# A chain of sequence mixers and feed-forward layers over 512 tokens

A Trainium2 kernel in Tile, and a series of changes to it. Each change is traced through the code, then its result is given.

The kernel passes a residual of eight [128, 512] tiles through a chain of mixers and feed-forward layers, each with its own SBUF and PSUM pools, and `mm3` builds a product from high and low parts. In nsa, a loop of 32 steps runs over four groups, four query blocks and two branches. `weights` makes the gated softmax weights of a step in a tile of tag "P", and `product` transposes them on TensorE and multiplies them with the values. The loop calls `weights` one step ahead of `product`, and loads the next group at (qb, br) == (1, 1). Tile derives the waits from the accesses to each tile and gives out slots by tag.

## The inputs

The reference program's inputs, by name, type and shape:

~~~text
x: float32 [1, 512, 1024]
even_norm_pre: float32 [1, 1024]
even_norm_post: float32 [1, 1024]
even_w_in: float32 [1, 1024, 6144]
rg_conv_w: float32 [1, 4, 1024]
rg_conv_b: float32 [1, 1024]
rg_gate_w: float32 [1, 2, 2, 8, 128, 128]
rg_gate_b: float32 [1, 2, 2, 8, 128]
rg_lambda: float32 [1, 2, 1024]
sc_conv_w: float32 [1, 3, 1024]
even_w_out: float32 [1, 2048, 1024]
odd_norm_pre: float32 [1, 1024]
odd_norm_post: float32 [1, 1024]
odd_w_in: float32 [1, 1024, 3104]
gla_w_gate_lr: float32 [1, 2, 16, 512]
gla_b_gate: float32 [1, 2, 512]
gla_norm_g: float32 [1, 256]
odd_w_out: float32 [1, 1024, 1024]
ffn1_norm_2: float32 [2, 1024]
ffn1_w_in_2: float32 [2, 1024, 5632]
ffn1_w_out_2: float32 [2, 2816, 1024]
mix_norm_2: float32 [2, 1024]
ffn2_norm_2: float32 [2, 1024]
ffn2_w_in_2: float32 [2, 1024, 5632]
ffn2_w_out_2: float32 [2, 2816, 1024]
sb_w_qkv_2: float32 [1, 1024, 3072]
sb_w_out_2: float32 [1, 1024, 1024]
kv_norm_2: float32 [1024]
nsa_w_kv_2: float32 [1024, 1536]
nsa_k_norm_2: float32 [3, 64]
cmp_pos_k_2: float32 [32, 64]
cmp_pos_v_2: float32 [32, 64]
cmp_k_w1_2: float32 [2048, 256]
cmp_k_w2_2: float32 [256, 64]
cmp_v_w1_2: float32 [2048, 256]
cmp_v_w2_2: float32 [256, 64]
nsa_w_in_2: float32 [1, 1024, 1072]
nsa_q_norm_2: float32 [1, 64]
nsa_w_out_2: float32 [1, 1024, 1024]
~~~

## The kernel

This version passes the check below. Parts that the changes do not touch are left out, as marked.

~~~python
from contextlib import ExitStack
import numpy as np
import concourse.bass as bass
import concourse.tile as tile
from concourse import mybir
F32 = mybir.dt.float32
F32R = mybir.dt.float32r
AF = mybir.ActivationFunctionType
OP = mybir.AluOpType
AX = mybir.AxisListType
PSUM = bass.MemoryType.PSUM
T = 512
WS = 2
FULL = slice(None)
HALVES = [slice(0, 256), slice(256, 512)]
EPS = 1e-6
NEG = -1e30
_COLS = [
    ("even_pre", 8), ("even_post", 8), ("odd_pre", 8), ("odd_post", 8),
    ("ffn1_0", 8), ("ffn1_1", 8), ("mix_0", 8), ("mix_1", 8), ("ffn2_0", 8), ("ffn2_1", 8), ("kv", 8),
    ("conv_w", 32), ("conv_b", 8), ("sc_w", 24), ("gate_b", 32), ("lam", 16), ("b_gate", 8),
    ("pos_k", 16), ("pos_v", 16),
]
COL = {}
# ... lines 25 to 28 left out
NCOL = _n
_CC = [("ident", 128), ("one", 2), ("eps", 2), ("half", 2)]
_CG = [("low", 128), ("upp", 128), ("reset", 512)]
_CS = [("tri", 128), ("neg", 128), ("past", 128)]
_CN = [("causal", 512), ("cos", 32), ("sin", 32), ("ccos", 8), ("csin", 8), ("cmask", 128), ("anyv", 4), ("bmask", 4)]
def _offsets(cols):
    o, n = {}, 0
    for k, w in cols:
        o[k] = (n, w)
        n += w
    return o, n
class Table:
    def __init__(self, t, cols):
        self.t, (self.o, self.n) = t, _offsets(cols)
    def __getitem__(self, k):
        n, w = self.o[k]
        return self.t[:, n:n + w]
class Kernel:
    def __init__(self, tc, A, start=None, stop=None):
        self.tc, self.nc, self.A, self.start, self.stop = tc, tc.nc, A, start, stop
    def tmp(self, w=512, dt=F32, name="tmp"):
        return self.tp.tile([128, w], dt, tag="tmp" if dt == F32 else "tmpr", name=name)
    def wload(self, src, n=2048):
        nc = self.nc
        ws = self.sb.tile([128, n], F32, tag="ws", name="ws")
        wh = self.sb.tile([128, n], F32R, tag="wh", name="wh")
        wl = self.sb.tile([128, n], F32R, tag="wl", name="wl")
# ... lines 56 to 62 left out
    def mm3(self, ps, L, R, start, stop):
        mm = self.nc.tensor.matmul
        mm(ps, L[0], R[0], start=start, stop=False)
        mm(ps, L[0], R[1], start=False, stop=False)
        mm(ps, L[1], R[0], start=False, stop=stop)
    def hilo(self, src, hi, lo):
        self.nc.scalar.activation(hi, src, AF.Copy)
        self.nc.vector.tensor_tensor(lo, src, hi.bitcast(F32), OP.subtract)
    def proj(self, w, x, width=256, nk=8, ms=None):
        wh, wl = w
        ms = range(width // 128) if ms is None else ms
        out = [self.pj.tile([128, T], F32, tag="pj", name="pj") for _ in ms]
        for ps, m in zip(out, ms):
            for k in range(nk):
                s = slice(k * width + m * 128, k * width + m * 128 + 128)
                self.mm3(ps, (wh[:, s], wl[:, s]), (x[0][:, k, :], x[1][:, k, :]), k == 0, k == nk - 1)
        return out
    def proj_t(self, w, x, tt):
        wh, wl = w
        ps = self.pj.tile([128, 256], F32, tag="pj", name="pjt")
        s = slice(tt * 128, tt * 128 + 128)
        for k in range(8):
            c = slice(k * 256, k * 256 + 256)
            self.mm3(ps, (x[0][:, k, s], x[1][:, k, s]), (wh[:, c], wl[:, c]), k == 0, k == 7)
        return ps
    def sq_acc(self, N, src, m, s=FULL):
        nc = self.nc
        if m == 0:
            if s.start in (None, 0):
                N["acc"] = self.sb.tile([128, T], F32, tag="acc", name="acc")
            nc.scalar.activation(N["acc"][:, s], src, AF.Square)
        else:
            q = self.sb.tile([128, T], F32, tag="sq", name="sq")
            nc.scalar.activation(q[:, s], src, AF.Square)
            nc.gpsimd.tensor_tensor(N["acc"][:, s], N["acc"][:, s], q[:, s], OP.add)
    def rstd(self, N, s=FULL):
        nc = self.nc
        if s.start in (None, 0):
            N["R"] = self.sb.tile([128, T], F32, tag="R", name="R")
# ... lines 102 to 104 left out
        ps = self.pss.tile([128, T], F32, tag="ss", name="ss")[:, s]
# ... lines 106 to 111 left out
    def newton(self, ms, y, t, table=True):
        nc = self.nc
        if table:
            nc.scalar.activation(y, ms, AF.Abs_reciprocal_sqrt)
        else:
            nc.scalar.activation(y, ms, AF.Ln)
            nc.scalar.activation(y, y, AF.Exp, scale=-0.5)
        nc.vector.tensor_tensor(t, ms, y, OP.mult)
        nc.vector.tensor_tensor(t, t, y, OP.mult)
        nc.vector.tensor_scalar(t, t, -0.5, 1.5, op0=OP.mult, op1=OP.add)
    def r_tok(self, R):
        nc = self.nc
        ps = self.pss.tile([128, 4, 128], F32, tag="ss", name="rt")
        for j in range(4):
            nc.tensor.transpose(ps[:, j, :], R[:, 128 * j:128 * j + 128], self.ident)
        r = self.sb.tile([128, 4], F32, tag="rtok", name="rtok")
        nc.vector.tensor_copy(r, ps[:, :, 0])
        return r
    def xg_new(self):
        return (self.sb.tile([128, 8, T], F32R, tag="xh", name="xh"),
                self.sb.tile([128, 8, T], F32R, tag="xl", name="xl"))
    def xg(self, xg, m, g, s=FULL):
        nc = self.nc
        gc = self.prm[:, COL[g] + m:COL[g] + m + 1]
        nc.scalar.activation(xg[0][:, m, s], self.h[m][:, s], AF.Copy, scale=gc)
        nc.vector.scalar_tensor_tensor(xg[1][:, m, s], self.h[m][:, s], gc, xg[0][:, m, s].bitcast(F32),
                                       op0=OP.mult, op1=OP.subtract)
    def finish(self, m, g, s=FULL):
        if g is None:
            self.nc.sync.dma_start(self.A["out"][:, m, s], self.h[m][:, s])
            return
        if m == 0 and s.start in (None, 0):
            self.xn, self.N = self.xg_new(), {}
        self.xg(self.xn, m, g, s)
        self.sq_acc(self.N, self.h[m][:, s], m, s)
    def post(self, N, x, tag, g, nxt, s):
        nc = self.nc
        for m in range(8):
            gc = self.prm[:, COL[g] + m:COL[g] + m + 1]
            t = self.tp.tile([128, 256], F32, tag=tag, name="xs")
# ... lines 152 to 156 left out
    def out_post(self, chunks, Y, x, tag, g, nxt):
        nc = self.nc
        W, N = [self.wload(c) for c in chunks], {}
        A, B = HALVES
        def out(m, s):
            wh, wl = W[m // 4]
            ps = self.pj.tile([128, T], F32, tag="pj", name="y")
            for k in range(4):
                c = slice(k * 512 + m % 4 * 128, k * 512 + m % 4 * 128 + 128)
                self.mm3(ps[:, s], (wh[:, c], wl[:, c]), [t[:, s] for t in Y[k]], k == 0, k == 3)
            nc.vector.tensor_tensor(self.h[m][:, s], ps[:, s], self.h[m][:, s], OP.add)
            self.sq_acc(N, self.h[m][:, s], m, s)
# ... lines 169 to 179 left out
    def out_part(self, m, w, Y, first):
        wh, wl = w
        ps = self.pj.tile([128, T], F32, tag="pj", name="y")
# ... lines 183 to 189 left out
    def begin(self, ws, x):
        out = [[self.pj.tile([128, T], F32, tag="pj", name="pj") for _ in range(2)] for _ in ws]
# ... lines 192 to 203 left out
    def run(self):
        tc, nc, A = self.tc, self.nc, self.A
        with ExitStack() as stack:
            sb0 = stack.enter_context(tc.tile_pool(name="sb", bufs=1))
            self.dr = stack.enter_context(tc.tile_pool(name="dr", bufs=1, space=bass.MemoryType.DRAM))
# ... lines 209 to 211 left out
            cc = sb0.tile([128, _offsets(_CC)[1]], F32, name="cc")
            self.h = [sb0.tile([128, T], F32, name=f"h{m}") for m in range(8)]
            self.prm = sb0.tile([128, NCOL], F32, name="prm")
# ... lines 215 to 222 left out
            self.ones = sb0.tile([128, 128], F32R, name="ones")
# ... lines 224 to 242 left out
    def even(self):
        tc, nc, A, prm = self.tc, self.nc, self.A, self.prm
        x, N = self.xn, self.N
        def col(k, j):
            return prm[:, COL[k] + j:COL[k] + j + 1]
        with tc.tile_pool(name="ev", bufs=1, reuse_waits="tile") as p0, tc.tile_pool(name="evp", bufs=1, space=PSUM, reuse_waits="tile") as pp:
# ... lines 249 to 251 left out
            def et():
                return p.tile([128, T], F32, tag="et", name="et")
            sm = p.tile([128, 8, 16], F32, tag="sm", name="sm")
# ... lines 255 to 271 left out
            hb = p0.tile([128, 32], F32, name="hb")
            nc.vector.tensor_scalar(hb, prm[:, COL["gate_b"]:COL["gate_b"] + 32], 0.5, None, op0=OP.mult)
            def scaled(ps, dst):
                nc.vector.tensor_tensor(dst, ps, N["R"], OP.mult)
            def conv(pad, n, w, m, bias, out):
                if bias is None:
                    nc.vector.tensor_scalar(out, pad[:, 0:T], col(w, m), None, op0=OP.mult)
                else:
                    nc.vector.tensor_scalar(out, pad[:, 0:T], col(w, m), bias, op0=OP.mult, op1=OP.add)
                for k in range(1, n):
                    nc.vector.scalar_tensor_tensor(out, pad[:, k:k + T], col(w, 8 * k + m), out,
                                                   op0=OP.mult, op1=OP.add)
            def padded(left, n):
                t = p.tile([128, 516], F32, tag="pad", name="pad")
                nc.gpsimd.memset(t[:, 0:left], 0.0)
                nc.gpsimd.memset(t[:, left + T:T + n - 1], 0.0)
                return t
            def gates(c, gw, ua, ur, sz, yh, yl):
                ths, as_, tis = [], [], []
                t2 = p.tile([128, 2, T], F32, tag="e2", name="t2")
                for d in range(2):
                    for i in range(2):
                        ps = self.pj.tile([128, T], F32, tag="g", name="g")
# ... lines 295 to 319 left out
            def silu2(ps):
                z = et()
                scaled(ps, z)
                sz = p.tile([128, T], F32, tag="sz", name="sz")
                nc.scalar.activation(sz, z, AF.Tanh, scale=0.5)
                nc.vector.scalar_tensor_tensor(sz, sz, 1.0, z, op0=OP.add, op1=OP.mult)
                return sz
            Y = gw = None
            for i in range(4):
# ... lines 329 to 331 left out
                Y = [(p.tile([128, T], F32R, tag="yh", name="yh"), p.tile([128, T], F32R, tag="yl", name="yl"))
# ... lines 333 to 336 left out
                for m in range(2):
# ... lines 338 to 340 left out
                    ua = p.tile([128, T], F32, tag="ua", name="ua")
                    c = 2 * i + m
                    conv(pad, 4, "conv_w", c, col("conv_b", c), ua)
                    ur = (p.tile([128, T], F32R, tag="uar", name="uh"), p.tile([128, T], F32R, tag="uar", name="ul"))
# ... lines 345 to 383 left out
            self.resid = self.dr.tile([128, 8, T], F32, name="resid")
            for m in range(8):
                nc.sync.dma_start(self.resid[:, m, :], self.h[m])
    def odd(self):
        tc, nc, A, prm = self.tc, self.nc, self.A, self.prm
        x, N = self.xn, self.N
        with tc.tile_pool(name="od", bufs=1, reuse_waits="tile") as p0, \
                tc.tile_pool(name="odp", bufs=1, space=PSUM, reuse_waits="tile") as pp:
# ... lines 392 to 394 left out
            cg = p0.tile([128, _offsets(_CG)[1]], F32, name="cg")
# ... lines 396 to 398 left out
            def blocks(t):
                return t.rearrange("p (b t) -> p b t", t=128)
            def low_rank():
                wh, wl = self.wload(A["od_lr"], 256)
                ps = ps_.tile([128, T], F32, tag="pj", name="lr")
# ... lines 404 to 408 left out
                lrs = p0.tile([128, T], F32R, name="lrs")
# ... lines 410 to 412 left out
                ws = self.sb.tile([128, 2, T], F32, tag="ws", name="wgs")
# ... lines 414 to 417 left out
                wt = self.sb.tile([128, 2, T], F32R, tag="wh", name="wgh")
                wg = p0.tile([128, 2, T], F32R, name="wg")
# ... lines 420 to 423 left out
            def decay(h, d):
                ps = ps_.tile([128, T], F32, tag="z", name="z")
# ... lines 426 to 436 left out
                sm = p.tile([128, 3, 4], F32, tag="sm", name="sm")
# ... lines 438 to 445 left out
            def scaled(q, k, e, u):
                nc.vector.tensor_tensor(e, q, e, OP.mult)
                nc.vector.tensor_tensor(u, k, u, OP.mult)
                Q, K = ([p.tile([128, T], F32R, tag="tmpr", name="gq") for _ in range(2)] for _ in range(2))
                self.hilo(u, *K)
                self.hilo(e, *Q)
                return Q, K
            def scores(d, u, Q, K):
                pt = ps_.tile([128, 4, 128], F32, tag="c", name="kt")
                for j in range(4):
                    nc.tensor.transpose(pt[:, j, :], u[:, 128 * j:128 * j + 128], self.ident)
                KT = [p.tile([128, 4, 128], F32R, tag="tmpr", name="gt") for _ in range(2)]
                self.hilo(pt, *KT)
                ps = ps_.tile([128, 4, 128], F32, tag="c", name="A")
# ... lines 460 to 466 left out
            def states(d, KT, V, sm):
                S, out = None, {}
                order = [0, 1, 2, 3] if d == 0 else [3, 2, 1, 0]
                for a, j in enumerate(order[:3]):
                    ps = ps_.tile([128, 256], F32, tag="c", name="U")
                    self.mm3(ps, (KT[0][:, j, :], KT[1][:, j, :]), V[j], True, True)
                    Sn = p.tile([128, 256], F32, tag="S", name="S")
# ... lines 474 to 478 left out
                    S = Sn
                    n = order[a + 1]
                    f = sm[:, 0, n:n + 1]
                    Sh, Sl = (p.tile([128, 256], F32R, tag="Sh", name="Sh") for _ in range(2))
# ... lines 483 to 486 left out
            def values(h):
                w, V = self.wload(A["od_v"][h]), []
                for j in range(4):
                    ps = self.proj_t(w, x, j)
                    f = rt[:, j:j + 1]
                    vh, vl = (p.tile([128, 256], F32R, tag=t, name=t) for t in ("vh", "vl"))
# ... lines 493 to 496 left out
            def gate(h):
                w = self.wload(A["od_r"][h])
                gr = p.tile([128, 4, 256], F32, tag="gr", name="gr")
# ... lines 500 to 506 left out
            def outputs(AT, V, Qs, Ss):
                st = p.tile([128, 4, 4], F32, tag="sm", name="st")
                pos = []
                for j in range(4):
                    if j % 2 == 0:
                        po = ps_.tile([128, 2, 256], F32, tag="o", name="o")
# ... lines 513 to 518 left out
                    sq = p.tile([128, 256], F32, tag="o", name="sq")
# ... lines 520 to 526 left out
            def gated(pos, y, gr):
                pt = [ps_.tile([128, 4, 128], F32, tag="c", name="ot") for _ in range(2)]
                for j in range(4):
                    o = p.tile([128, 256], F32, tag="o", name="o")
# ... lines 531 to 533 left out
                O = []
                for e in range(2):
                    oh = p.tile([128, 4, 128], F32R, tag="oh", name="oh")
                    ol = p.tile([128, 4, 128], F32R, tag="ol", name="ol")
# ... lines 538 to 540 left out
            def queries(hp):
# ... lines 542 to 544 left out
                for m in range(2):
                    q = p.tile([128, T], F32, tag="qk", name="q")
                    nc.vector.scalar_tensor_tensor(q, pq[m], 128.0 ** -0.5, N["R"], op0=OP.mult, op1=OP.mult)
                    qk.append([q])
                for m in range(2):
                    pk = self.proj(wk, x, ms=[m])[0]
                    k = p.tile([128, T], F32, tag="qk", name="k")
# ... lines 552 to 557 left out
            E = [decay(0, d) for d in range(2)]
            V = values(0)
            O = []
            for h in range(4):
# ... lines 562 to 570 left out
                AT = [p.tile([128, T], F32R, tag="tmpr", name="at") for _ in range(2)]
# ... lines 572 to 576 left out
                if h < 3:
                    E = [decay(h + 1, d) for d in range(2)]
                pos, y = outputs(AT, V, Q, Ss)
                if h < 3:
                    V = values(h + 1)
                O += gated(pos, y, gr)
                if h == 1:
# ... lines 584 to 587 left out
                    O = []
            self.out_post([A["od_out"][1, n] for n in range(2)], O, self.resid, "S", "odd_post", "ffn1_0")
    def sb_mixer(self):
        tc, nc, A = self.tc, self.nc, self.A
        x, N = self.xn, self.N
        with tc.tile_pool(name="sa", bufs=1, reuse_waits="tile") as p0, \
                tc.tile_pool(name="sap", bufs=1, space=PSUM, reuse_waits="tile") as pp:
# ... lines 595 to 597 left out
            cs = p0.tile([128, 384], F32, name="cs")
            nc.sync.dma_start(cs, A["cs"])
            csr = p0.tile([128, 256], F32R, name="csr")
            nc.vector.tensor_copy(csr, cs[:, :256])
            tri, neg = csr[:, :128], csr[:, 128:]
            O = []
            banks = [[(0, 0, 512)], [(1, 0, 384), (3, 384, 128)], [(2, 0, 256)]]
            place = {kb: (i, c, w) for i, bank in enumerate(banks) for kb, c, w in bank}
            def logs(q, kh, kl):
                zs, Ls = [], []
                for bank in banks:
                    W = sum(w for _, _, w in bank)
                    z = ps_.tile([128, T], F32, tag="z", name="z")
# ... lines 611 to 616 left out
                    u, L = (p.tile([128, T], F32, tag="tmp", name="lt") for _ in range(2))
# ... lines 618 to 624 left out
                    lh, ll = (p.tile([128, T], F32R, tag="tmpr", name="lr") for _ in range(2))
# ... lines 626 to 629 left out
            def rest(hd, V, zs, Ls):
                ws = []
                for bank, z in zip(banks, zs):
                    W = sum(w for _, _, w in bank)
# ... lines 634 to 641 left out
                    u = p.tile([128, T], F32, tag="wt", name="wt")
                    nc.scalar.activation(u[:, :W], z[:, :W], AF.Exp)
                    wh, wl = (p.tile([128, T], F32R, tag="wr", name="wr") for _ in range(2))
                    self.hilo(u[:, :W], wh[:, :W], wl[:, :W])
                    ws.append((wh, wl))
                o = ps_.tile([64, T], F32, tag="o", name="o")
# ... lines 648 to 652 left out
                if hd % 2 == 0:
                    O.append((p.tile([128, T], F32R, tag="oh", name="oh"), p.tile([128, T], F32R, tag="ol", name="ol")))
# ... lines 655 to 657 left out
            def st():
                return p.tile([128, T], F32R, tag="st", name="st")
            def values(i):
                w, V = self.wload(A["sb_v"][i]), []
                for j in range(4):
                    ps = self.proj_t(w, x, j)
                    f = rt[:, j:j + 1]
                    vh, vl = (p.tile([128, 256], F32R, tag=t, name=t) for t in ("vh", "vl"))
                    nc.scalar.activation(vh, ps, AF.Copy, scale=f)
                    nc.vector.scalar_tensor_tensor(vl, ps, f, vh.bitcast(F32), op0=OP.mult, op1=OP.subtract)
                    V.append((vh, vl))
                return V
            def pair(pr):
                w = self.wload(A["sb_qk"][pr])
                if pr == 0:
                    pq, pk = self.begin([w], x)[0]
                    tc.keep_in_program_order(nc.scalar.preload_act_table_set("natural_log_exp_and_others"))
                else:
                    pq, pk = self.proj(w, x)
                q, k = self.tmp(), self.tmp()
                nc.vector.scalar_tensor_tensor(q, pq, 0.125, N["R"], op0=OP.mult, op1=OP.mult)
                nc.vector.tensor_tensor(k, pk, N["R"], OP.mult)
                return self.stack(q, k, st)
            def out(hf):
                for n in range(2):
                    wh, wl = self.wload(A["sb_out"][hf, n])
                    for m in range(4):
                        ps = ps_.tile([128, T], F32, tag="pj", name="y")
                        for k in range(4):
                            s = slice(k * 512 + m * 128, k * 512 + m * 128 + 128)
                            self.mm3(ps, (wh[:, s], wl[:, s]), O[4 * hf + k], k == 0, k == 3)
                        h = self.h[4 * n + m]
                        nc.vector.tensor_tensor(h, ps, h, OP.add)
                        if hf:
                            self.finish(4 * n + m, "ffn2_0")
            P = pair(0)
            rt = self.r_tok(N["R"])
            nxt = logs(*P[0])
            Vn = values(0)
            for hd in range(16):
                cur = nxt
                if hd % 4 == 0:
                    V = Vn
                if hd < 15:
                    if hd % 2:
                        P = pair(hd // 2 + 1)
                    nxt = logs(*P[(hd + 1) % 2])
                rest(hd, V, *cur)
                if hd == 7:
# ... lines 707 to 710 left out
    def stack(self, q, k, st):
        nc = self.nc
        out = []
        for e in range(2):
# ... lines 715 to 720 left out
            if k is not None:
# ... lines 722 to 725 left out
                nc.vector.tensor_tensor(kl[b], k[a], kh[a].bitcast(F32), OP.subtract)
            out.append((qs, kh, kl))
        return out
    def bcast(self, pool, src, n, name):
        t = pool.tile([128, n], F32, name=name)
        self.nc.sync.dma_start(t, bass.AP(tensor=src.tensor, offset=src.offset, ap=[[0, 128], [1, n]]))
        return t
    def norm_rope(self, x, sq, groups, heads, gain, cos, sin, sm, rp):
        nc = self.nc
        n = groups * heads
        xv = x.rearrange("p t h d -> p (t h) d")
        nc.scalar.activation(sq, xv, AF.Square)
        ss, ms, y, t = (sm[:, j, :n] for j in range(4))
        nc.vector.tensor_reduce(ss, sq, AX.X, OP.add)
        nc.vector.tensor_scalar(ms, ss, 1.0 / 64, EPS, op0=OP.mult, op1=OP.add)
        self.newton(ms, y, t)
        nc.vector.tensor_tensor(y, y, t, OP.mult)
        nc.vector.tensor_tensor(xv, xv, y[:, :, None].to_broadcast([128, n, 64]), OP.mult)
        nc.gpsimd.tensor_tensor(xv, xv, gain[:, None, :].to_broadcast([128, n, 64]), OP.mult)
        c = cos[:, :, None, :].to_broadcast([128, groups, heads, 8])
        s = sin[:, :, None, :].to_broadcast([128, groups, heads, 8])
        x1, x2 = x[:, :, :, 0:8], x[:, :, :, 8:16]
        a, b = (rp[:, j] for j in range(2))
        nc.vector.tensor_tensor(a, x1, s, OP.mult)
        nc.vector.tensor_tensor(b, x2, s, OP.mult)
        nc.vector.tensor_tensor(x1, x1, c, OP.mult)
        nc.vector.tensor_tensor(x2, x2, c, OP.mult)
        nc.vector.tensor_tensor(x1, x1, b, OP.subtract)
        nc.vector.tensor_tensor(x2, x2, a, OP.add)
    def heads_t(self, p, w, x, rt, gain, cos, sin):
        nc = self.nc
        xt = p.tile([128, 4, 4, 64], F32, tag="xt", name="xt")
        for j in range(4):
            ps = self.proj_t(w, x, j)
            nc.vector.tensor_scalar(xt[:, j].rearrange("p h d -> p (h d)"), ps, rt[:, j:j + 1], None, op0=OP.mult)
        sq = p.tile([128, 16, 64], F32, tag="xsq", name="xsq")
        sm = p.tile([128, 4, 16], F32, tag="sm", name="sm")
        rp = p.tile([128, 2, 4, 4, 8], F32, tag="rp", name="rp")
        self.norm_rope(xt, sq, 4, 4, gain, cos, sin, sm, rp)
        out = []
        for e in range(2):
            pt = self.pj.tile([128, 4, 128], F32, tag="t", name="pt")
            for j in range(4):
                nc.tensor.transpose(pt[:, j, :], xt[:, j, 2 * e:2 * e + 2, :].rearrange("p h d -> p (h d)"), self.ident)
            out.append(pt.rearrange("p t d -> p (t d)"))
        return out
    def consts_n(self, p0):
        cn = p0.tile([128, _offsets(_CN)[1]], F32, name="cn")
        self.nc.sync.dma_start(cn, self.A["cn"])
        cn = Table(cn, _CN)
        return cn, cn["cos"].rearrange("p (t d) -> p t d", d=8), cn["sin"].rearrange("p (t d) -> p t d", d=8)
    def shared_kv(self):
        tc, nc, A, prm = self.tc, self.nc, self.A, self.prm
        x, N = self.xn, self.N
        pk = self.stack_.enter_context(tc.tile_pool(name="kvp", bufs=1))
        self.kc = [pk.tile([128, 128], F32R, name=f"kc{i}") for i in range(2)]
        self.vc = [pk.tile([128, 4, 64], F32R, name=f"vc{i}") for i in range(2)]
        self.ks = self.dr.tile([2, 2, 128, T], F32, name="ks")
        self.vs = self.dr.tile([2, 4, 128, 256], F32, name="vs")
        with tc.tile_pool(name="kv", bufs=1, reuse_waits="tile") as p0, tc.tile_pool(name="kvq", bufs=1, space=PSUM, reuse_waits="tile") as pp:
            p = Bufs(p0, {"tmp": 6, "tmpr": 2, "xt": 2, "xsq": 1, "sm": 2, "rp": 2, "xs": 2, "xp": 6, "ht": 2})
            self.tp = p
            self.pj = self.pss = Bufs(pp, {"pj": 3, "hid": 1, "c": 2, "t": 1, "ss": 1})
            cn, cos, sin = self.consts_n(p0)
            gains = [self.bcast(p0, A["k_norm"][i:i + 1], 64, f"kg{i}") for i in range(3)]
            raw = []
            for i in range(2):
                w = self.wload(A["kv_w"][i])
                pm = self.proj(w, x) if i else self.begin([w], x)[0]
                xs = p.tile([128, 4, 544], F32, tag="xs", name="xs")
                nc.gpsimd.memset(xs[:, :, 511:544], 0.0)
                R = N["R"]
                for m in range(2):
                    for e in range(2):
                        a = slice(64 * e, 64 * e + 64)
                        nc.vector.tensor_tensor(xs[:64, 2 * m + e, :T], pm[m][a], R[a], OP.mult)
                        nc.vector.tensor_tensor(xs[64:, 2 * m + e, :T - 1], pm[m][a, 1:], R[a, 1:], OP.mult)
                raw.append(xs)
            rt = self.r_tok(R)
            def values(br):
                w = self.wload(A["kv_w"][3 + 2 * br])
                for j in range(4):
                    ps = self.proj_t(w, x, j)
                    t = self.tmp(256)
                    nc.scalar.activation(t, ps, AF.Copy, scale=rt[:, j:j + 1])
                    nc.sync.dma_start(self.vs[br, j], t)
            def keys(br):
                w = self.wload(A["kv_w"][2 + 2 * br])
                for e, pt in enumerate(self.heads_t(p, w, x, rt, gains[1 + br], cos, sin)):
                    t = self.tmp()
                    nc.scalar.activation(t, pt, AF.Copy)
                    nc.sync.dma_start(self.ks[br, e], t)
            for i, kind in enumerate("kv"):
                values(i)
                xs = raw[i]
                ps = self.pj.tile([128, 256], F32, tag="hid", name="hid")
                for c in range(2):
                    w1 = self.wload(A[f"c{kind}_w1"][c])
                    for q in range(8):
                        b = 8 * c + q
                        pos = prm[:, COL[f"pos_{kind}"] + b:COL[f"pos_{kind}"] + b + 1]
                        xb = xs[:, :, 2 * b:2 * b + 512:16]
                        xh = p.tile([128, 4, 32], F32R, tag="xp", name="xph")
                        xl = p.tile([128, 4, 32], F32R, tag="xp", name="xpl")
# ... lines 830 to 833 left out
                        self.mm3(ps, f, (w1[0][:, s], w1[1][:, s]), b == 0, b == 15)
                hid = self.tmp(256)
                nc.scalar.activation(hid, ps, AF.Silu)
                pt = self.pj.tile([128, 2, 128], F32, tag="c", name="ht")
# ... lines 838 to 841 left out
                if kind == "k":
                    hh, hl = self.tmp(256, F32R), self.tmp(256, F32R)
                    self.hilo(pt.rearrange("p e n -> p (e n)"), hh, hl)
                    po = self.pj.tile([128, 64], F32, tag="c", name="kc")
# ... lines 846 to 848 left out
                    kc, sq = self.tmp(128), self.tmp(64)
                    nc.vector.tensor_copy(kc[:, :64], po)
                    sm = p.tile([128, 4, 16], F32, tag="sm", name="smc")
                    rp = p.tile([128, 2, 1, 1, 8], F32, tag="rp", name="rpc")
                    k4 = kc[:, :64].rearrange("p (a b d) -> p a b d", a=1, b=1)
                    self.norm_rope(k4, sq[:, None, :], 1, 1, gains[0], cn["ccos"][:, None, :], cn["csin"][:, None, :],
                                   sm, rp)
                    nc.vector.tensor_copy(kc[:, 64:], kc[:, :64])
                    pc = self.pj.tile([128, 128], F32, tag="c", name="kct")
                    nc.tensor.transpose(pc, kc, self.ident)
                    self.hilo(pc, *self.kc)
                else:
                    hh = p.tile([128, 2, 4, 4, 32], F32R, tag="ht", name="hh")
                    hl = p.tile([128, 2, 4, 4, 32], F32R, tag="ht", name="hl")
# ... lines 863 to 865 left out
                    po = self.pj.tile([128, 4, 64], F32, tag="c", name="vc")
# ... lines 867 to 876 left out
    def nsa(self):
        tc, nc, A = self.tc, self.nc, self.A
        x, N = self.xn, self.N
        with tc.tile_pool(name="ns", bufs=1, reuse_waits="tile") as p0, \
                tc.tile_pool(name="nsp", bufs=1, space=PSUM, reuse_waits="tile") as pp:
            p = self.tp = Bufs(p0, {"tmp": 3, "tmpr": 5, "xt": 1, "P": 2, "sm": 2, "rp": 1, "qst": 8, "kst": 6, "v": 4,
                                    "sc": 3, "c1": 4, "oh": 1, "ol": 1}, {"xsq": "P"})
            ps_ = self.pj = self.pss = Bufs(pp, {"pj": 2, "S": 2, "t": 2, "o": 2}, {"ss": "o"})
            cn, cos, sin = self.consts_n(p0)
            qg = self.bcast(p0, A["q_norm"], 64, "qg")
            nc.vector.tensor_scalar(qg, qg, 0.125, None, op0=OP.mult)
            gates = p0.tile([128, 4, 48], F32, name="gates")
            def st(tag):
                return lambda: p.tile([128, T], F32R, tag=tag, name=tag)
            def gating():
                wh, wl = self.wload(A["ns_gate"], 384)
                ps = ps_.tile([128, T], F32, tag="pj", name="gate")
# ... lines 894 to 896 left out
                self.rstd(N)
                t = self.tmp()
                nc.scalar.activation(t[:48], ps[:48], AF.Copy)
                rt = self.r_tok(N["R"])
                pt = ps_.tile([128, 4, 48], F32, tag="pj", name="gt")
# ... lines 902 to 906 left out
            def group(g):
                w = self.wload(A["ns_q"][g])
                qs = []
                for pt in self.heads_t(p, w, x, rt, qg, cos, sin):
                    qs += [t[0] for t in self.stack(pt, None, st("qst"))]
                ks, vs = [], []
                a = slice(64 * (g % 2), 64 * (g % 2) + 64)
                b = slice(64 - 64 * (g % 2), 128 - 64 * (g % 2))
                for br in range(2):
                    t = self.tmp()
                    nc.sync.dma_start(t[a], self.ks[br, g // 2, a])
                    kh, kl = st("kst")(), st("kst")()
                    nc.scalar.activation(kh[a], t[a], AF.Copy)
                    nc.scalar.activation(kh[b], t[a], AF.Copy)
                    nc.vector.tensor_tensor(kl[a], t[a], kh[a].bitcast(F32), OP.subtract)
                    nc.vector.tensor_tensor(kl[b], t[a], kh[a].bitcast(F32), OP.subtract)
                    ks.append((kh, kl))
                    t = self.tmp(256)
                    tv = t.rearrange("p (j d) -> p j d", j=4)
                    nc.sync.dma_start(tv, self.vs[br, :, :, 64 * g:64 * g + 64].rearrange("j p d -> p j d"))
                    v = [p.tile([128, 4, 64], F32R, tag="v", name="v") for _ in range(2)]
                    self.hilo(tv, *v)
                    vs.append(v)
                return qs, ks, vs
            def compressed(g, qs):
                sc = p.tile([128, T], F32, tag="sc", name="sc")
                for r in range(4):
                    ps = ps_.tile([128, T], F32, tag="S", name="Sc")
                    for i in range(2):
                        nc.tensor.matmul(ps[:32], self.kc[i][:, 32 * g:32 * g + 32], qs[r], start=i == 0, stop=i == 1)
                    nc.scalar.activation(sc[32 * r:32 * r + 32], ps[:32], AF.Copy)
                pt = ps_.tile([128, 4, 128], F32, tag="t", name="ct")
                for j in range(4):
                    nc.tensor.transpose(pt[:, j, :], sc[:, 128 * j:128 * j + 128], self.ident)
                pc = p.tile([128, 4, 4, 32], F32, tag="sc", name="pc")
                msk = cn["cmask"].rearrange("p (j n) -> p j n", j=4)[:, :, None, :].to_broadcast([128, 4, 4, 32])
                nc.vector.tensor_tensor(pc, pt.rearrange("p j (r n) -> p j r n", r=4), msk, OP.add)
                c1 = p.tile([128, 4, 16], F32, tag="c1", name="c1")
                mx, l, f = (c1[:, i, :] for i in range(3))
                pv = pc.rearrange("p j r n -> p (j r) n")
                nc.vector.tensor_reduce(mx, pv, AX.X, OP.max)
                nc.vector.tensor_tensor(pv, pv, mx[:, :, None].to_broadcast([128, 16, 32]), OP.subtract)
                nc.scalar.activation(pv, pv, AF.Exp)
                nc.vector.tensor_reduce(l, pv, AX.X, OP.add)
                nc.vector.reciprocal(f, l)
                f4 = f.rearrange("p (j r) -> p j r", r=4)
                nc.vector.tensor_tensor(f4, f4, gates[:, :, 4 * g:4 * g + 4], OP.mult)
                nc.vector.tensor_tensor(f4, f4, cn["anyv"][:, :, None].to_broadcast([128, 4, 4]), OP.mult)
                nc.vector.tensor_tensor(pv, pv, f[:, :, None].to_broadcast([128, 16, 32]), OP.mult)
                pt = ps_.tile([128, 4, 128], F32, tag="t", name="pct")
                for j in range(4):
                    nc.tensor.transpose(pt[:, j, :], pc[:, j].rearrange("p r n -> p (r n)"), self.ident)
                C = [p.tile([128, 4, 128], F32R, tag="sc", name="ch") for _ in range(2)]
                self.hilo(pt, *C)
                return C
            def weights(g, qb, br, G):
                qs, ks, _ = G
                nk = 128 * qb + 128
                P = p.tile([128, 4, T], F32, tag="P", name="P")
                c1 = p.tile([128, 4, 4], F32, tag="c1", name="c1s")
                mx, ng, l, f = (c1[:, i, :] for i in range(4))
                for r in range(4):
                    ps = ps_.tile([128, T], F32, tag="S", name="S")
                    for i in range(2):
                        nc.tensor.matmul(ps[:, :nk], qs[r][:, nk - 128:nk], ks[br][i][:, :nk], start=i == 0, stop=i == 1)
                    nc.vector.tensor_tensor_reduce(P[:, r, :nk], ps[:, :nk], cn["causal"][:, T - nk:], 1.0, -3e38,
                                                   OP.add, OP.max, mx[:, r:r + 1])
                nc.vector.tensor_scalar(ng, mx, -1.0, None, op0=OP.mult)
                for r in range(4):
                    nc.scalar.activation(P[:, r, :nk], P[:, r, :nk], AF.Exp, bias=ng[:, r:r + 1], accum_out=l[:, r:r + 1])
                nc.vector.reciprocal(f, l)
                gi = 16 * (br + 1) + 4 * g
                nc.vector.tensor_tensor(f, f, gates[:, qb, gi:gi + 4], OP.mult)
                for r in range(4):
                    nc.vector.tensor_scalar(P[:, r, :nk], P[:, r, :nk], f[:, r:r + 1], None, op0=OP.mult)
                return [P[:, r, :] for r in range(4)]
            def product(g, qb, br, G, P, C, o):
                of = o.rearrange("p r q -> p (r q)")
                if br == 0:
                    e = [self.tmp(dt=F32R) for _ in range(2)]
                    bm = cn["bmask"][:, :, None].to_broadcast([128, 4, 128])
                    for t, c in zip(e, C):
                        nc.gpsimd.tensor_tensor(t.rearrange("p (r q) -> p r q", r=4),
                                                c[:, qb:qb + 1, :].bitcast(F32).to_broadcast([128, 4, 128]), bm, OP.mult)
                    self.mm3(of, (self.vc[0][:, g, :], self.vc[1][:, g, :]), e, True, False)
                vh, vl = G[2][br]
                for kb in range(qb + 1):
                    pt = ps_.tile([128, 4, 128], F32, tag="t", name="pt")
                    for r in range(4):
                        nc.tensor.transpose(pt[:, r, :], P[r][:, 128 * kb:128 * kb + 128], self.ident)
                    th, tl = self.tmp(dt=F32R), self.tmp(dt=F32R)
                    self.hilo(pt.rearrange("p r q -> p (r q)"), th, tl)
                    self.mm3(of, (vh[:, kb, :], vl[:, kb, :]), (th, tl), False, br == 1 and kb == qb)
                if br == 1:
                    for e in range(2):
                        a = slice(64 * e, 64 * e + 64)
                        self.hilo(o[:, e::2, :], *[t[a, 2 * (g % 2):2 * (g % 2) + 2, 128 * qb:128 * qb + 128] for t in O])
            def out(hf):
                for n in range(2):
                    wh, wl = self.wload(A["ns_out"][hf, n])
                    for m in range(4):
                        ps = ps_.tile([128, T], F32, tag="pj", name="y")
                        for k in range(4):
                            s = slice(k * 512 + m * 128, k * 512 + m * 128 + 128)
                            self.mm3(ps, (wh[:, s], wl[:, s]), (O[0][:, k, :], O[1][:, k, :]), k == 0, k == 3)
                        h = self.h[4 * n + m]
                        nc.vector.tensor_tensor(h, ps, h, OP.add)
                        if hf:
                            self.finish(4 * n + m, "ffn2_1")
            rt = gating()
            G = Gn = group(0)
            C = Cn = compressed(0, G[0])
            steps = [(g, qb, br) for g in range(4) for qb in range(4) for br in range(2)]
            nxt = weights(*steps[0], G)
            O = o = None
            for i, (g, qb, br) in enumerate(steps):
                P = nxt
                if (qb, br) == (0, 0):
                    G, C = Gn, Cn
                    if g % 2 == 0:
                        O = [p.tile([128, 4, T], F32R, tag=t, name=t) for t in ("oh", "ol")]
                if (qb, br) == (1, 1) and g < 3:
                    Gn = group(g + 1)
                if (qb, br) == (3, 0) and g < 3:
                    Cn = compressed(g + 1, Gn[0])
                if i < 31:
                    nxt = weights(*steps[i + 1], Gn if steps[i + 1][0] > g else G)
                if br == 0:
                    o = ps_.tile([64, 4, 128], F32, tag="o", name="o")
                product(g, qb, br, G, P, C, o)
                if (qb, br) == (3, 1) and g % 2:
                    out(g // 2)
    def ffn(self, f, nxt):
        tc, nc, A = self.tc, self.nc, self.A
        x, N = self.xn, self.N
        with tc.tile_pool(name=f"ffn{f}", bufs=1, reuse_waits="tile") as p0, \
                tc.tile_pool(name=f"ffnp{f}", bufs=1, space=PSUM, reuse_waits="tile") as pp:
            p = self.tp = Bufs(p0, {"uh": 6, "ul": 6, "ft": 6, "tmp": 4, "tmpr": 2})
            self.pj = self.pss = Bufs(pp, {"pj": 7, "ss": 1})
            c = 0
            for hf, n in ((0, 6), (1, 5)):
                U = []
                for j in range(n):
                    wa = self.wload(A[f"ffn_in{f}"][2 * c])
                    wb = self.wload(A[f"ffn_in{f}"][2 * c + 1])
                    uh = p.tile([128, 2, T], F32R, tag="uh", name="uh")
                    ul = p.tile([128, 2, T], F32R, tag="ul", name="ul")
                    pa, pb = self.begin([wa, wb], x) if c == 0 else (None, None)
                    for m in range(2):
                        a_ = pa[m] if pa else self.proj(wa, x, ms=[m])[0]
                        b_ = pb[m] if pb else self.proj(wb, x, ms=[m])[0]
                        a = p.tile([128, T], F32, tag="ft", name="a")
                        nc.vector.tensor_tensor(a, a_, N["R"], OP.mult)
                        s = p.tile([128, T], F32, tag="ft", name="s")
                        nc.scalar.activation(s, a, AF.Silu)
                        u = p.tile([128, T], F32, tag="ft", name="u")
                        nc.vector.tensor_tensor(u, b_, s, OP.mult)
                        self.hilo(u, uh[:, m, :], ul[:, m, :])
                    U.append((uh, ul))
                    c += 1
                for m in range(8):
                    wh, wl = self.wload(A[f"ffn_out{f}{hf}"][m], 256 * n)
                    ps = self.pj.tile([128, T], F32, tag="pj", name="y")
                    for k in range(2 * n):
                        s = slice(128 * k, 128 * k + 128)
                        uh, ul = U[k // 2]
                        self.mm3(ps, (wh[:, s], wl[:, s]), (uh[:, k % 2, :], ul[:, k % 2, :]), k == 0, k == 2 * n - 1)
                    t = p.tile([128, T], F32, tag="ft", name="yt")
                    nc.vector.scalar_tensor_tensor(t, ps, 0.5, N["R"], op0=OP.mult, op1=OP.mult)
                    nc.vector.tensor_tensor(self.h[m], self.h[m], t, OP.add)
                    if hf:
                        self.finish(m, nxt)
class Bufs:
    def __init__(self, pool, bufs, same={}):
        self.pool, self.bufs, self.same = pool, bufs, same
    def tile(self, shape, dt, tag, name):
        tag = self.same.get(tag, tag)
        return self.pool.tile(shape, dt, tag=tag, name=name, bufs=self.bufs[tag])
def _cols(w, width=256):
    k, n = w.shape
    return w.reshape(k // 128, 128, n // width, width).transpose(2, 1, 0, 3).reshape(n // width, 128, -1)
def _feat(v):
    return v.reshape(-1, 128).T
def _rope(pos):
    inv = np.power(np.float32(500000.0), -np.arange(0, 16, 2, dtype=np.float32) / np.float32(16))
    ang = pos.astype(np.float32)[:, None] * inv.astype(np.float32)[None, :]
    return np.cos(ang).astype(np.float32), np.sin(ang).astype(np.float32)
def _constants():
    p = np.arange(128)
# ... lines 1096 to 1103 left out
    t = np.arange(4)[None, :] * 128 + p[:, None]
    cos, sin = _rope(t.reshape(-1))
    n = np.arange(32)
    ccos, csin = _rope(n * 16 + 31)
    valid = (n[None, None, :] * 16 + 31 <= t[:, :, None]) & (n < 31)
    cn = np.concatenate([
        causal, cos.reshape(128, 32), sin.reshape(128, 32), np.tile(ccos, (4, 1)), np.tile(csin, (4, 1)),
# ... lines 1111 to 1113 left out
def arrays(I):
    I = {k: np.asarray(v) for k, v in I.items()}
# ... lines 1116 to 1166 left out
def kernel(**inputs):
# ... lines 1168 to 1171 left out
    A = {k[3:]: nc.dram_tensor(k, v.shape, mybir.dt.from_np(v.dtype), kind="ExternalInput").ap() for k, v in a.items()}
    A["out"] = nc.dram_tensor("out", (128, 8, T), F32, kind="ExternalOutput").ap()
# ... lines 1174 to 1179 left out
~~~

## The check

Each version is built for the chip and then run in the instruction-level simulator with its race detector on. The run must end, and the outputs must be finite and agree with the reference within bounds. A version can fail by a data race (a PSUM bank conflict among them), a semaphore race, a deadlock, NaN or inf, wrong values, a read of memory that it has not written, or a refusal by the build. The simulator fills memory that was never written with NaN and refuses most reads of bytes that still belong to an earlier tile. Tile gives a tile its slot at its first write; tiles of one tag take their slots in the order in which the code first writes them, while other ready work may be reordered; a deadlock over slots is found when the kernel is built.

## Change 1, to the kernel above

This one passes the check and is taken as given; later changes start from it.

~~~diff
--- before.py
+++ after.py
@@ -1034,6 +1034,8 @@
                 if br == 0:
                     o = ps_.tile([64, 4, 128], F32, tag="o", name="o")
                 product(g, qb, br, G, P, C, o)
+                if i < 30:
+                    nxt.append(weights(*steps[i + 2], Gn if steps[i + 2][0] > g else G))
                 if (qb, br) == (3, 1) and g % 2:
                     out(g // 2)
     def ffn(self, f, nxt):
~~~

## Change 2, on top of change 1

~~~diff
--- before.py
+++ after.py
@@ -730,13 +730,16 @@
         t = pool.tile([128, n], F32, name=name)
         self.nc.sync.dma_start(t, bass.AP(tensor=src.tensor, offset=src.offset, ap=[[0, 128], [1, n]]))
         return t
-    def norm_rope(self, x, sq, groups, heads, gain, cos, sin, sm, rp):
+    def norm_rope(self, x, groups, heads, gain, cos, sin, sm, rp):
         nc = self.nc
         n = groups * heads
         xv = x.rearrange("p t h d -> p (t h) d")
-        nc.scalar.activation(sq, xv, AF.Square)
         ss, ms, y, t = (sm[:, j, :n] for j in range(4))
-        nc.vector.tensor_reduce(ss, sq, AX.X, OP.add)
+        for a in range(0, n, 8):
+            b = min(n, a + 8)
+            sq = self.tmp(64 * (b - a)).rearrange("p (h d) -> p h d", d=64)
+            nc.scalar.activation(sq, xv[:, a:b], AF.Square)
+            nc.vector.tensor_reduce(ss[:, a:b], sq, AX.X, OP.add)
         nc.vector.tensor_scalar(ms, ss, 1.0 / 64, EPS, op0=OP.mult, op1=OP.add)
         self.newton(ms, y, t)
         nc.vector.tensor_tensor(y, y, t, OP.mult)
@@ -758,10 +761,9 @@
         for j in range(4):
             ps = self.proj_t(w, x, j)
             nc.vector.tensor_scalar(xt[:, j].rearrange("p h d -> p (h d)"), ps, rt[:, j:j + 1], None, op0=OP.mult)
-        sq = p.tile([128, 16, 64], F32, tag="xsq", name="xsq")
         sm = p.tile([128, 4, 16], F32, tag="sm", name="sm")
         rp = p.tile([128, 2, 4, 4, 8], F32, tag="rp", name="rp")
-        self.norm_rope(xt, sq, 4, 4, gain, cos, sin, sm, rp)
+        self.norm_rope(xt, 4, 4, gain, cos, sin, sm, rp)
         out = []
         for e in range(2):
             pt = self.pj.tile([128, 4, 128], F32, tag="t", name="pt")
@@ -783,7 +785,7 @@
         self.ks = self.dr.tile([2, 2, 128, T], F32, name="ks")
         self.vs = self.dr.tile([2, 4, 128, 256], F32, name="vs")
         with tc.tile_pool(name="kv", bufs=1, reuse_waits="tile") as p0, tc.tile_pool(name="kvq", bufs=1, space=PSUM, reuse_waits="tile") as pp:
-            p = Bufs(p0, {"tmp": 6, "tmpr": 2, "xt": 2, "xsq": 1, "sm": 2, "rp": 2, "xs": 2, "xp": 6, "ht": 2})
+            p = Bufs(p0, {"tmp": 6, "tmpr": 2, "xt": 2, "sm": 2, "rp": 2, "xs": 2, "xp": 6, "ht": 2})
             self.tp = p
             self.pj = self.pss = Bufs(pp, {"pj": 3, "hid": 1, "c": 2, "t": 1, "ss": 1})
             cn, cos, sin = self.consts_n(p0)
@@ -846,12 +848,12 @@
                     for e in range(2):
                         s = slice(128 * e, 128 * e + 128)
                         self.mm3(po, (hh[:, s], hl[:, s]), w2[e], e == 0, e == 1)
-                    kc, sq = self.tmp(128), self.tmp(64)
+                    kc = self.tmp(128)
                     nc.vector.tensor_copy(kc[:, :64], po)
                     sm = p.tile([128, 4, 16], F32, tag="sm", name="smc")
                     rp = p.tile([128, 2, 1, 1, 8], F32, tag="rp", name="rpc")
                     k4 = kc[:, :64].rearrange("p (a b d) -> p a b d", a=1, b=1)
-                    self.norm_rope(k4, sq[:, None, :], 1, 1, gains[0], cn["ccos"][:, None, :], cn["csin"][:, None, :],
+                    self.norm_rope(k4, 1, 1, gains[0], cn["ccos"][:, None, :], cn["csin"][:, None, :],
                                    sm, rp)
                     nc.vector.tensor_copy(kc[:, 64:], kc[:, :64])
                     pc = self.pj.tile([128, 128], F32, tag="c", name="kct")
@@ -880,7 +882,7 @@
         with tc.tile_pool(name="ns", bufs=1, reuse_waits="tile") as p0, \
                 tc.tile_pool(name="nsp", bufs=1, space=PSUM, reuse_waits="tile") as pp:
             p = self.tp = Bufs(p0, {"tmp": 3, "tmpr": 5, "xt": 1, "P": 2, "sm": 2, "rp": 1, "qst": 8, "kst": 6, "v": 4,
-                                    "sc": 3, "c1": 4, "oh": 1, "ol": 1}, {"xsq": "P"})
+                                    "sc": 3, "c1": 4, "oh": 1, "ol": 1}, {})
             ps_ = self.pj = self.pss = Bufs(pp, {"pj": 2, "S": 2, "t": 2, "o": 2}, {"ss": "o"})
             cn, cos, sin = self.consts_n(p0)
             qg = self.bcast(p0, A["q_norm"], 64, "qg")
@@ -1029,8 +1031,6 @@
                     Gn = group(g + 1)
                 if (qb, br) == (3, 0) and g < 3:
                     Cn = compressed(g + 1, Gn[0])
-                if i < 31:
-                    nxt = weights(*steps[i + 1], Gn if steps[i + 1][0] > g else G)
                 if br == 0:
                     o = ps_.tile([64, 4, 128], F32, tag="o", name="o")
                 product(g, qb, br, G, P, C, o)
~~~

norm_rope now squares into tmp tiles of up to eight heads instead of an xsq tile, and the loop's weights call for steps[i + 1] is removed. Two things are to be checked: whether the tmp slots in shared_kv and nsa can serve the squares beside the other tmp tiles, and whether the P that product receives holds its own step's weights in every column it transposes.

In `norm_rope`, n is 16 for `heads_t` and 1 for the compressed key, so the loop makes two tmp tiles of 512 columns or one of 64. Each ends at its `tensor_reduce`. In shared_kv, with 6 slots, kc is the tile that stays live across its square. In nsa, with 3, the squares precede group's four loads; the first load drains into free kst slots, and the other three may wait for `weights` and `product`, which take no tmp tile. The slots suffice.

`nxt = weights(*steps[0], G)` makes one list of four slices, and the loop now only appends to it. `P = nxt` is that list in all 32 steps, and `P[r]` with `r in range(4)` never reaches an appended element. Step 1, (0, 0, 1), thus multiplies branch 1's values by branch 0's weights. With nk = 128, only columns 0 to 127 were written; wherever qb is above 0, first in step 2, `P[r][:, 128 * kb:128 * kb + 128]` also transposes columns that hold no weight. Step 0's tile keeps one "P" slot, the appended tiles pass through the other, so the build ends and the outputs are wrong.

Verdict: it gives wrong values.

Result: the version gave wrong values.

~~~text
output 0 (1, 512, 1024): relative error 3.795e+01 (under 2e-2 is asked for); farthest at (0, 496, 171): -11994.61328125 for 36.216678619384766
~~~

## Change 3, on top of change 1

~~~diff
--- before.py
+++ after.py
@@ -730,13 +730,16 @@
         t = pool.tile([128, n], F32, name=name)
         self.nc.sync.dma_start(t, bass.AP(tensor=src.tensor, offset=src.offset, ap=[[0, 128], [1, n]]))
         return t
-    def norm_rope(self, x, sq, groups, heads, gain, cos, sin, sm, rp):
+    def norm_rope(self, x, groups, heads, gain, cos, sin, sm, rp):
         nc = self.nc
         n = groups * heads
         xv = x.rearrange("p t h d -> p (t h) d")
-        nc.scalar.activation(sq, xv, AF.Square)
         ss, ms, y, t = (sm[:, j, :n] for j in range(4))
-        nc.vector.tensor_reduce(ss, sq, AX.X, OP.add)
+        for a in range(0, n, 8):
+            b = min(n, a + 8)
+            sq = self.tmp(64 * (b - a)).rearrange("p (h d) -> p h d", d=64)
+            nc.scalar.activation(sq, xv[:, a:b], AF.Square)
+            nc.vector.tensor_reduce(ss[:, a:b], sq, AX.X, OP.add)
         nc.vector.tensor_scalar(ms, ss, 1.0 / 64, EPS, op0=OP.mult, op1=OP.add)
         self.newton(ms, y, t)
         nc.vector.tensor_tensor(y, y, t, OP.mult)
@@ -758,10 +761,9 @@
         for j in range(4):
             ps = self.proj_t(w, x, j)
             nc.vector.tensor_scalar(xt[:, j].rearrange("p h d -> p (h d)"), ps, rt[:, j:j + 1], None, op0=OP.mult)
-        sq = p.tile([128, 16, 64], F32, tag="xsq", name="xsq")
         sm = p.tile([128, 4, 16], F32, tag="sm", name="sm")
         rp = p.tile([128, 2, 4, 4, 8], F32, tag="rp", name="rp")
-        self.norm_rope(xt, sq, 4, 4, gain, cos, sin, sm, rp)
+        self.norm_rope(xt, 4, 4, gain, cos, sin, sm, rp)
         out = []
         for e in range(2):
             pt = self.pj.tile([128, 4, 128], F32, tag="t", name="pt")
@@ -783,7 +785,7 @@
         self.ks = self.dr.tile([2, 2, 128, T], F32, name="ks")
         self.vs = self.dr.tile([2, 4, 128, 256], F32, name="vs")
         with tc.tile_pool(name="kv", bufs=1, reuse_waits="tile") as p0, tc.tile_pool(name="kvq", bufs=1, space=PSUM, reuse_waits="tile") as pp:
-            p = Bufs(p0, {"tmp": 6, "tmpr": 2, "xt": 2, "xsq": 1, "sm": 2, "rp": 2, "xs": 2, "xp": 6, "ht": 2})
+            p = Bufs(p0, {"tmp": 6, "tmpr": 2, "xt": 2, "sm": 2, "rp": 2, "xs": 2, "xp": 6, "ht": 2})
             self.tp = p
             self.pj = self.pss = Bufs(pp, {"pj": 3, "hid": 1, "c": 2, "t": 1, "ss": 1})
             cn, cos, sin = self.consts_n(p0)
@@ -846,12 +848,12 @@
                     for e in range(2):
                         s = slice(128 * e, 128 * e + 128)
                         self.mm3(po, (hh[:, s], hl[:, s]), w2[e], e == 0, e == 1)
-                    kc, sq = self.tmp(128), self.tmp(64)
+                    kc = self.tmp(128)
                     nc.vector.tensor_copy(kc[:, :64], po)
                     sm = p.tile([128, 4, 16], F32, tag="sm", name="smc")
                     rp = p.tile([128, 2, 1, 1, 8], F32, tag="rp", name="rpc")
                     k4 = kc[:, :64].rearrange("p (a b d) -> p a b d", a=1, b=1)
-                    self.norm_rope(k4, sq[:, None, :], 1, 1, gains[0], cn["ccos"][:, None, :], cn["csin"][:, None, :],
+                    self.norm_rope(k4, 1, 1, gains[0], cn["ccos"][:, None, :], cn["csin"][:, None, :],
                                    sm, rp)
                     nc.vector.tensor_copy(kc[:, 64:], kc[:, :64])
                     pc = self.pj.tile([128, 128], F32, tag="c", name="kct")
@@ -880,7 +882,7 @@
         with tc.tile_pool(name="ns", bufs=1, reuse_waits="tile") as p0, \
                 tc.tile_pool(name="nsp", bufs=1, space=PSUM, reuse_waits="tile") as pp:
             p = self.tp = Bufs(p0, {"tmp": 3, "tmpr": 5, "xt": 1, "P": 2, "sm": 2, "rp": 1, "qst": 8, "kst": 6, "v": 4,
-                                    "sc": 3, "c1": 4, "oh": 1, "ol": 1}, {"xsq": "P"})
+                                    "sc": 3, "c1": 4, "oh": 1, "ol": 1}, {})
             ps_ = self.pj = self.pss = Bufs(pp, {"pj": 2, "S": 2, "t": 2, "o": 2}, {"ss": "o"})
             cn, cos, sin = self.consts_n(p0)
             qg = self.bcast(p0, A["q_norm"], 64, "qg")
@@ -1017,10 +1019,10 @@
             G = Gn = group(0)
             C = Cn = compressed(0, G[0])
             steps = [(g, qb, br) for g in range(4) for qb in range(4) for br in range(2)]
-            nxt = weights(*steps[0], G)
+            nxt = [weights(*steps[0], G), weights(*steps[1], G)]
             O = o = None
             for i, (g, qb, br) in enumerate(steps):
-                P = nxt
+                P = nxt.pop(0)
                 if (qb, br) == (0, 0):
                     G, C = Gn, Cn
                     if g % 2 == 0:
@@ -1029,8 +1031,6 @@
                     Gn = group(g + 1)
                 if (qb, br) == (3, 0) and g < 3:
                     Cn = compressed(g + 1, Gn[0])
-                if i < 31:
-                    nxt = weights(*steps[i + 1], Gn if steps[i + 1][0] > g else G)
                 if br == 0:
                     o = ps_.tile([64, 4, 128], F32, tag="o", name="o")
                 product(g, qb, br, G, P, C, o)
~~~

norm_rope now squares into tmp tiles instead of xsq, and nxt becomes a queue that starts with two steps' weights, popped at each step and refilled after product. Two things are to be checked: whether the two "P" slots can hold both the popped P and the queued one without a circular wait, and whether the three tmp slots in nsa can serve the squares beside group's loads.

The queue starts as steps 0 and 1; iteration i pops step i and, while i < 30, appends step i + 2, so `product` always receives its own step's slices. For the last two steps of a group the appended weights use Gn, made at (1, 1). Tag "P" now serves `weights` alone. In iteration i its two slots hold steps i and i + 1. Step i + 2's tile takes the slot that `product` of step i, the line above, releases. No tile of that tag comes between, so every wait is for earlier code.

In nsa the squares of one group are two tmp tiles of 512 columns, each ended by its `tensor_reduce`, and both precede the four loads. Of the loads, the first drains into two free kst slots. The other three can fill all 3 tmp slots until kst and v slots fall free. Those are freed by `weights` of step (g, 3, 0) and `product` of (g, 3, 0) and (g, 3, 1), which use no tmp tile. All of these stand before the next group call, whose squares then find slots.

Verdict: it passes the check.

Result: the version passed the check.

## Change 4, on top of change 1

~~~diff
--- before.py
+++ after.py
@@ -1017,10 +1017,10 @@
             G = Gn = group(0)
             C = Cn = compressed(0, G[0])
             steps = [(g, qb, br) for g in range(4) for qb in range(4) for br in range(2)]
-            nxt = weights(*steps[0], G)
+            nxt = [weights(*steps[0], G), weights(*steps[1], G)]
             O = o = None
             for i, (g, qb, br) in enumerate(steps):
-                P = nxt
+                P = nxt.pop(0)
                 if (qb, br) == (0, 0):
                     G, C = Gn, Cn
                     if g % 2 == 0:
@@ -1029,8 +1029,6 @@
                     Gn = group(g + 1)
                 if (qb, br) == (3, 0) and g < 3:
                     Cn = compressed(g + 1, Gn[0])
-                if i < 31:
-                    nxt = weights(*steps[i + 1], Gn if steps[i + 1][0] > g else G)
                 if br == 0:
                     o = ps_.tile([64, 4, 128], F32, tag="o", name="o")
                 product(g, qb, br, G, P, C, o)
~~~

nxt becomes a queue that starts with the weights of two steps, is popped at each step and is refilled for steps[i + 2] after product. Two things are to be checked: whether nxt.pop(0) gives each product the weights of its own step, made from the right group, and whether each xsq tile, which shares the two slots of tag "P", can get one without a circular wait.

The queue starts as steps 0 and 1; iteration i pops step i and appends step i + 2, up to step 31. Where steps[i + 2] lies in the next group, Gn has been made by the call at (1, 1). Each `product` gets its own weights.

Iteration 3 is (0, 1, 1). By then the tiles of steps 3 and 4 have been written, by the appends of iterations 1 and 2, and they fill both slots of tag "P". `Gn = group(g + 1)` now calls `heads_t`, whose xsq tile maps to "P" and must wait for one of them. Step 3's tile is released by `product` of step 3, below the group call, and step 4's by a later one.

That `product` could run first only if its transposes could write. Their pt tiles have tag "t" of `ps_`, which is also self.pj, and `heads_t` writes two tiles of tag "t" earlier in the code. Those transpose xt after `norm_rope`, which needs xsq. So xsq waits for `product`, `product` for the "t" tiles of `heads_t`, and these for xsq: a deadlock.

Verdict: it deadlocks.

Result: the version deadlocked.

~~~text
DeadlockException: Deadlock detected!
Tile v_17860 (needed by I-17862, InstActivation from kernel.py::69) is waiting for a slot of tag 'v' (without tag= or offset=, a tile's tag is its name) of pool 'ns' (bufs=4); all of that tag's slots are held by v_17421, v_17422, v_17435, v_17436.
Tile kst_17866 (needed by I-17868, InstActivation from kernel.py::919) is waiting for a slot of tag 'kst' (without tag= or offset=, a tile's tag is its name) of pool 'ns' (bufs=6); all of that tag's slots are held by kst_17413, kst_17414, kst_17427, kst_17428, kst_17852, kst_17853.
Tile tmp_18594 (needed by I-18595, InstDMACopy from kernel.py::917) is waiting for a slot of tag 'tmp' (without tag= or offset=, a tile's tag is its name) of pool 'ns' (bufs=3); all of that tag's slots are held by tmp_17858, tmp_17864, tmp_17872.
[cut]
~~~
